# A change to a kernel

A Trainium2 kernel in raw Bass. Each change is traced through the code before it is run; then its result is given, and at the end why.

## The inputs

From the reference program:

~~~python
D_MODEL = 1024
BATCH = 1
SEQ = 1024
DEPTH = 2
BLOCK = 128
ROPE_THETA = 500000.0
ROPE_FRACTION = 4
EPS = 1e-6
CONV_CH = 512
CONV_K = 3
DIFF_HEADS = 4
DIFF_DK = 64
DIFF_DV = 128
SWA_Q_HEADS = 16
SWA_KV_HEADS = 4
SWA_HEAD_DIM = 64
SWA_WINDOW = 128
MEM_LEN = 256
XATTN_HEADS = 4
XATTN_HEAD_DIM = 128
N_GROUPS = 4
EXPERTS_PER_GROUP = 8
N_EXPERTS = N_GROUPS * EXPERTS_PER_GROUP
TOP_K = 2
EXPERT_HIDDEN = 512
A_IN = 3 * CONV_CH
DIFF_QK = DIFF_HEADS * 2 * DIFF_DK
B_IN = 2 * DIFF_QK + DIFF_HEADS * DIFF_DV
HYB_IN = A_IN + B_IN
HYB_OUT = CONV_CH + DIFF_HEADS * DIFF_DV
SWA_QW = SWA_Q_HEADS * SWA_HEAD_DIM
SWA_KVW = SWA_KV_HEADS * SWA_HEAD_DIM
SWA_IN = SWA_QW + 2 * SWA_KVW
XATTN_W = XATTN_HEADS * XATTN_HEAD_DIM
kernel_name = "hybrid_conv_diffattn_swa_sink_xmem_hmoe"
_drawn_inputs = setup_inputs
def setup_inputs(seed: int = 0) -> dict:
    key = jax.random.key(seed)
    ks = iter(jax.random.split(key, 32))
    n_even = (DEPTH + 1) // 2
    n_odd = DEPTH // 2
    f32 = jnp.float32
    def nrm(shape, scale):
        return jax.random.normal(next(ks), shape, f32) * scale
    def gain(shape):
        return 1.0 + 0.05 * jax.random.normal(next(ks), shape, f32)
    D = D_MODEL
    return {
        "x": nrm((BATCH, SEQ, D), 1.0),
        "mem": nrm((BATCH, MEM_LEN, D), 1.0),
        "mem_norm": gain((D,)),
        "mem_w_kv": nrm((D, 2 * XATTN_W), D ** -0.5),
        "norm_mix": gain((DEPTH, D)),
        "norm_xattn": gain((DEPTH, D)),
        "norm_ffn": gain((DEPTH, D)),
        "hyb_w_in": nrm((n_even, D, HYB_IN), D ** -0.5),
        "hyb_conv_w": nrm((n_even, CONV_K, CONV_CH), CONV_K ** -0.5),
        "diff_lambda": nrm((n_even, 4, DIFF_DK), 0.1),
        "diff_subln": gain((n_even, DIFF_DV)),
        "hyb_w_out": nrm((n_even, HYB_OUT, D), HYB_OUT ** -0.5),
        "swa_w_qkv": nrm((n_odd, D, SWA_IN), D ** -0.5),
        "swa_b_qkv": nrm((n_odd, SWA_IN), 0.02),
        "swa_sinks": nrm((n_odd, SWA_Q_HEADS), 0.5),
        "swa_w_out": nrm((n_odd, SWA_QW, D), SWA_QW ** -0.5),
        "swa_b_out": nrm((n_odd, D), 0.02),
        "xattn_w_q": nrm((DEPTH, D, XATTN_W), D ** -0.5),
        "xattn_w_o": nrm((DEPTH, XATTN_W, D), XATTN_W ** -0.5),
        "moe_w_group": nrm((DEPTH, D, N_GROUPS), D ** -0.5),
        "moe_b_group": nrm((DEPTH, N_GROUPS), 0.01),
        "moe_w_router": nrm((DEPTH, D, N_EXPERTS), D ** -0.5),
        "moe_b_router": nrm((DEPTH, N_EXPERTS), 0.01),
        "moe_w_gate_up": nrm((DEPTH, N_EXPERTS, D, 2 * EXPERT_HIDDEN), D ** -0.5),
        "moe_w_down": nrm((DEPTH, N_EXPERTS, EXPERT_HIDDEN, D), EXPERT_HIDDEN ** -0.5),
        "final_norm": gain((D,)),
    }
def setup_inputs(seed=0):
    import zlib
    import numpy as np
    out = dict(_drawn_inputs(seed))
    spreads = {}
    factors = {'norm_xattn': 3.13, 'swa_sinks': 5.827, 'moe_b_group': 3.819, 'moe_b_router': 3.401}
    for name, (base, spread) in spreads.items():
        noise = np.random.default_rng([zlib.crc32(name.encode()), seed]).standard_normal(out[name].shape)
        drawn = base * np.exp(spread * noise) if base else spread * noise
        out[name] = __import__('jax').numpy.asarray(drawn.astype(out[name].dtype))
    for name, factor in factors.items():
        out[name] = (out[name] * factor).astype(out[name].dtype)
    return out
~~~

## The kernel

This version passes the check below. Parts that the changes do not touch are left out, as marked.

~~~python
import math
from contextlib import ExitStack
import concourse.bass as bass
from concourse import mybir
P = 128
ALU = mybir.AluOpType
ACT = mybir.ActivationFunctionType
F32 = mybir.dt.float32
BF16 = mybir.dt.bfloat16
U32 = mybir.dt.uint32
I32 = mybir.dt.int32
AX = mybir.AxisListType.X
D = 1024
S = 1024
KD = D // P
NB = S // P
# ... lines 17 to 22 left out
EH = 512
# ... lines 24 to 34 left out
V_CONV = V_GAIN + 7 * KD
V_SUBLN = V_CONV + 3 * 4
# ... lines 37 to 43 left out
def build(nc, x, mem, mem_norm, mem_w_kv, norm_mix, norm_xattn, norm_ffn, hyb_w_in, hyb_conv_w,
# ... lines 45 to 48 left out
    with ctx:
        def sb(name, shape, dt=F32):
            return ctx.enter_context(nc.sbuf_tensor(name, shape, dt))
        phase = []
        def sem(name, keep=False):
            s = nc.alloc_semaphore(name=name)
            if not keep:
                phase.append(s)
            return s
        credits = []
        def loop_sem(name, credit):
            s = sem(name)
            credits.append((s, credit))
            return s
        def give_credits(sp):
            for s, credit in credits:
                sp.sem_inc(s, credit)
            credits.clear()
# ... lines 67 to 70 left out
        xs = sb("xs", [P, NB, D])
        hT = sb("hT", [P, KD, S])
        yT = sb("yT", [P, KD, S])
        W = sb("W", [P, 14336])
        prob = sb("prob", [P, 2048])
        probT = sb("probT", [P, 1024])
        qk = sb("qk", [P, 3, S])
        raw = sb("raw", [P, S])
        tmp = sb("tmp", [P, S])
        val = sb("val", [P, 1024])
        rope = sb("rope", [P, 2, S])
# ... lines 82 to 93 left out
        conv_w = vecs[:, V_CONV:V_SUBLN].rearrange("p (t b) -> p t b", t=3)
# ... lines 95 to 97 left out
        neg_lam = sb("neg_lam", [P, 1])
# ... lines 99 to 104 left out
        nmax = sb("nmax", [P, 2, 4])
        psum_ = sb("psum_", [P, 2, 4])
        rsum = sb("rsum", [P, 2, 4])
        ratio = sb("ratio", [P, 2])
# ... lines 109 to 115 left out
        pairs = [ctx.enter_context(nc.psum_tensor(f"pair{i}", [P, 1024], F32)) for i in range(3)]
        A, B, C = (t[:, :] for t in pairs)
        pO = ctx.enter_context(nc.psum_tensor("pO", [P, 512], F32))
        pU = ctx.enter_context(nc.psum_tensor("pU", [P, 512], F32))
        h_dram = nc.dram_tensor("h_rows", [S, D], F32, kind="Internal").ap()
        y_dram = nc.dram_tensor("y_rows", [NT_MAX * TS, D], F32, kind="Internal").ap()
        slot = [W[:, 1024 * b:1024 * (b + 1)].rearrange("p (k n) -> p k n", k=KD) for b in range(6)]
        w_out = W[:, 6144:14336].rearrange("p (k n) -> p k n", k=KD)
# ... lines 124 to 127 left out
        s_wo = [sem(f"out_weights_loaded{i}", keep=True) for i in range(4)]
# ... lines 129 to 195 left out
        def stream(name, nblk, src, gain, feed, kin=0, w_ready=None, bias=None, dst=hT, rows=False,
# ... lines 197 to 215 left out
            with nc.Block() as block:
                @block.sync
                def _(sp):
                    if final:
                        sp.dma_start(gbc, final_norm.partition_broadcast(P)).then_inc(gfin, 16)
                    if bias is not None:
                        sp.dma_start(bbc, bias.partition_broadcast(P)).then_inc(gfin, 16)
# ... lines 223 to 251 left out
                def _(act):
                    for c in range(nblk):
                        if feed == "load":
                            act.wait_ge(s_x if src is xs else s_mem, 16 * (nblk))
# ... lines 256 to 259 left out
                        nc.scalar.activation(tmp[:, :], src[:, c, :], ACT.Square,
                                             accum_out=ssum[:, c:c + 1]).then_inc(ss_done, 1)
# ... lines 262 to 311 left out
                            nc.vector.tensor_tensor(fin[c % 2], xn[c % 2], gbc, ALU.mult).then_inc(fin_done, 1)
                    if not final:
                        evacuate(nblk - 1)
                @block.tensor
                def _(pe):
                    def transposes(c):
                        pe.wait_ge(xn_done, c + 1)
                        for h in range(2):
                            if c:
                                pe.wait_ge(ev_done, 2 * (c - 1) + h + 1)
                            for b in range(4):
                                k = 4 * h + b
                                ins = nc.tensor.transpose(C[:, k * P:(k + 1) * P],
# ... lines 325 to 331 stand in the diff
                                pe.wait_ge(x_done, c - 1)
                            for h in range(2):
                                for k in range(kin):
                                    ins = nc.tensor.matmul((A, B)[c % 2][:, 512 * h:512 * h + 512],
                                                           yT[:, k, c * P:(c + 1) * P],
                                                           w_out[:, k, 512 * h:512 * h + 512],
                                                           start=(k == 0), stop=(k == kin - 1))
                                ins.then_inc(pr_done, 1)
                            if c and not final:
                                transposes(c - 1)
                        elif not final:
                            transposes(c)
                    if feed == "project" and not final:
                        transposes(nblk - 1)
        def memory_kv():
            mm_done = sem("memkv_product")
            with nc.Block() as block:
                @block.tensor
                def _(pe):
                    pe.wait_ge(s_kv, 16)
                    for h in range(XH):
                        for k in range(KD):
                            ins = nc.tensor.matmul((A, B)[h // 2][:, 512 * (h % 2):512 * (h % 2) + MEM], w_out[:, k, h * P:(h + 1) * P],
                                                   memT[:, k, :], start=(k == 0), stop=(k == KD - 1))
                        ins.then_inc(mm_done, 1)
                    for m in range(MB):
                        for k in range(KD):
                            ins = nc.tensor.matmul(C[:, 512 * m:512 * m + 512], memT[:, k, m * P:(m + 1) * P],
                                                   w_out[:, k, 512:1024], start=(k == 0), stop=(k == KD - 1))
                        ins.then_inc(mm_done, 1)
                @block.scalar
                def _(act):
                    for h in range(XH):
                        act.wait_ge(mm_done, h + 1)
                        nc.scalar.activation(memK[:, h, :], (A, B)[h // 2][:, 512 * (h % 2):512 * (h % 2) + MEM], ACT.Copy)
                    for m in range(MB):
# ... lines 368 to 427 stand in the diff
                                                   raw[:, 512 * n:512 * n + 512], start=True, stop=True)
                        ins.then_inc(swapped, 1)
                    def scores(j, n):
# ... lines 431 to 446 stand in the diff
                                ins.then_inc(turned0, 1)
                        if n > 3:
# ... lines 449 to 596 stand in the diff
                        nc.vector.tensor_scalar(msq[:, :], ssum[:, :], 1.0 / P, EPS, ALU.mult,
                                                ALU.add).then_inc(sub_step, 1)
# ... lines 599 to 604 stand in the diff
            w_loaded = [sem(f"win_w{b}_loaded") for b in range(NBLK)]
            product = [loop_sem(f"win_product{b}", 1) for b in range(NBLK)]
            vb_loaded = sem("win_v_bias_loaded")
            raw_done = loop_sem("win_raw", 5)
            swapped = loop_sem("win_swapped", 5)
            rope_step = loop_sem("win_rope_step", 15)
            v_added = loop_sem("win_v_added", 1)
            scored = loop_sem("win_scores", NS)
            max_step = loop_sem("win_max_step", NS)
            maxed = loop_sem("win_max", NS)
            sunk = loop_sem("win_sink_difference", NS)
            exped = loop_sem("win_exp", NS)
            sunk_e = loop_sem("win_sink_exp", NS)
            summed = loop_sem("win_sum", NS)
            inverted = loop_sem("win_reciprocal", NS)
            turned0 = loop_sem("win_probT_psum_low", NS)
            turned1 = loop_sem("win_probT_psum_high", NS)
            copied0 = loop_sem("win_probT_low_copied", NS)
            copied1 = loop_sem("win_probT_high_copied", NS)
            weighed = loop_sem("win_pv", NS)
            scaled = loop_sem("win_o_scaled", NS)
            o_turned = loop_sem("win_oT_psum", NS)
            o_stored = loop_sem("win_oT_stored", NS)
            passed = sem("win_passed")
            w_src = swa_w_qkv[0].rearrange("(k p) n -> p k n", p=P)
            flat = [W[:, 1024 * b:1024 * (b + 1)] for b in range(6)]
            Q = [qk[:, 0, :], qk[:, 1, :], qk[:, 2, :], flat[3]]
            Kz = [flat[4], flat[5]]
# ... lines 633 to 643 left out
            with nc.Block() as block:
                @block.sync
                def _(sp):
                    give_credits(sp)
                    with sp.Fori(1, 3) as j:
                        for b in range(NBLK):
                            sp.wait_ge(product[(b + 3) % 6], j + 1 if b >= 3 else j)
                            sp.sem_inc(passed, 1)
                            if b == V_:
                                sp.dma_start(slot[b % 3], w_src[:, :, bass.ds((j - 1) * P + 1280, P)]
                                             ).then_inc(w_loaded[b], 16)
                                sp.wait_ge(turned1, j * NS)
                                sp.sem_inc(passed, 1)
                                sp.dma_start(vbias, vectors[:, bass.ds((j - 1) * P + V_VB, P)]
                                             ).then_inc(vb_loaded, 16)
                            elif b == K_:
                                sp.dma_start(slot[b % 3], w_src[:, :, bass.ds((j - 1) * P + 1024, P)]
                                             ).then_inc(w_loaded[b], 16)
                            else:
                                for h in range(2):
                                    sp.dma_start(slot[b % 3][:, :, 64 * h:64 * h + 64],
                                                 w_src[:, :, bass.ds((j - 1) * 512 + 256 * h + 64 * b, 64)]
                                                 ).then_inc(w_loaded[b], 16)
                    load_out_matrix(swa_w_out[0], 2)(sp)
                @block.tensor
                def _(pe):
                    def project(j, b):
                        pe.wait_ge(w_loaded[b], j * (16 if b == K_ else 32))
                        for n in range(2):
                            for k in range(KD):
                                ins = nc.tensor.matmul((A, B)[b % 2][:, 512 * n:512 * n + 512], slot[b % 3][:, k, :],
                                                       hT[:, k, 512 * n:512 * n + 512],
                                                       start=(k == 0), stop=(k == KD - 1))
                        ins.then_inc(product[b], 1)
                    def swap_halves(j, t):
                        pe.wait_ge(raw_done, j * 5 + t + 1)
                        pe.wait_ge(rope_step, j * 15 + 3 * t - 1)
# ... lines 681 to 683 left out
                        ins.then_inc(swapped, 1)
                    def scores(j, s):
                        n, g, w = s // 2, s % 2, width(s)
                        pe.wait_ge(exped, at(j, s - 2))
# ... lines 688 to 694 left out
                        ins.then_inc(scored, 1)
                    def turn(j, s):
                        pe.wait_ge(exped, at(j, s))
                        for r in range(4):
                            if r == 0:
                                pe.wait_ge(copied0, at(j, s - 1))
                            if r == 2:
                                pe.wait_ge(copied1, at(j, s - 1))
# ... lines 703 to 705 left out
                            if r % 2:
                                ins.then_inc((turned0, turned1)[r // 2], 1)
                    def weigh(j, s):
                        n, g, nb = s // 2, s % 2, width(s) // P
                        pe.wait_ge(scaled, at(j, s - 1))
                        for r in range(4):
                            if r % 2 == 0:
                                pe.wait_ge((copied0, copied1)[r // 2], at(j, s))
# ... lines 714 to 717 left out
                        ins.then_inc(weighed, 1)
                    def turn_out(j, s):
                        pe.wait_ge(scaled, at(j, s))
                        pe.wait_ge(o_stored, at(j, s - 1))
# ... lines 722 to 758 left out
                def _(act):
                    def exps(j, s):
                        w, i = width(s), s % 2
                        act.wait_ge(maxed, at(j, s))
                        act.wait_ge((turned0, turned1)[1], at(j, s - 2))
                        act.wait_ge(inverted, at(j, s - 2))
                        for r in range(4):
                            ins = nc.scalar.activation(PR[i][:, r, 0:w], SC[i][:, r, 0:w], ACT.Exp,
                                                       bias=nmax[:, i, r:r + 1], accum_out=psum_[:, i, r:r + 1])
                        ins.then_inc(exped, 1)
                        act.wait_ge(sunk, at(j, s))
                        nc.scalar.activation(sinkx[:, 2 + i, :], sinkx[:, i, :], ACT.Exp).then_inc(sunk_e, 1)
# ... lines 771 to 776 left out
                    with act.Fori(1, 3) as j:
                        for t in range(5):
# ... lines 779 to 781 left out
                            bias = k_bias[:, bass.ds(j - 1, 1)] if t == K_ else q_bias[:, bass.ds(4 * (j - 1) + t, 1)]
                            nc.scalar.activation(raw[:, :], (A, B)[t % 2], ACT.Identity, bias=bias,
                                                 scale=1.0 if t == K_ else 0.125).then_inc(raw_done, 1)
# ... lines 785 to 798 left out
                def _(dve):
                    def maxima(j, s):
                        w, i, g = width(s), s % 2, s % 2
                        dve.wait_ge(scored, at(j, s))
                        dve.wait_ge(exped, at(j, s - 2))
                        nc.vector.tensor_reduce(nmax[:, i, :], SC[i][:, :, 0:w], AX, ALU.max,
                                                negate=True).then_inc(max_step, 1)
                        dve.wait_ge(max_step, at(j, s))
                        nc.vector.tensor_tensor(nmax[:, i, :], nmax[:, i, :],
                                                sinks[:, 1, bass.ds(8 * (j - 1) + 4 * g, 4)],
                                                ALU.min).then_inc(maxed, 1)
                        dve.wait_ge(maxed, at(j, s))
                        dve.wait_ge(sunk_e, at(j, s - 2))
                        nc.vector.tensor_tensor(sinkx[:, i, :], nmax[:, i, :],
                                                sinks[:, 0, bass.ds(8 * (j - 1) + 4 * g, 4)],
                                                ALU.add).then_inc(sunk, 1)
                    nc.vector.memset(Kz[0][64:128, :], 0.0)
                    nc.vector.memset(Kz[1][0:64, :], 0.0)
                    with dve.Fori(1, 3) as j:
                        for t in range(5):
                            parts = [(Kz[0], 0, 64), (Kz[1], 64, 128)] if t == K_ else [(Q[t], 0, P)]
# ... lines 820 to 916 left out
                    def project(j, b, pair):
                        pe.wait_ge(w_loaded[b], (j * 16 + 16) * (2 if windowed and b == 2 else 1))
                        for n in range(2):
                            for k in range(KD):
                                ins = nc.tensor.matmul(pair[:, 512 * n:512 * n + 512], slot[b][:, k, :],
                                                       hT[:, k, 512 * n:512 * n + 512],
                                                       start=(k == 0), stop=(k == KD - 1))
                        ins.then_inc(product[b], 1)
# ... lines 925 to 1315 left out
        def experts(l, w_gu, w_dn):
# ... lines 1317 to 1327 left out
            passed = sem(n_ + "_passed")
# ... lines 1329 to 1338 left out
            with nc.Block() as block:
# ... lines 1340 to 1352 left out
                def _(pool):
                    def gather(at, i, register):
                        nc.gpsimd.tensor_copy(icol[0:TS, i:i + 1], slots[0:TS, bass.ds(at, 1)]).then_inc(idx_ready, 1)
                        pool.wait_ge(idx_ready, at + 3)
                        if register:
                            pool.sem_inc(passed, 1)
# ... lines 1359 to 1369 left out
                    for u in range(2):
                        pool.wait_ge(gathered[u], n * 16 + 16)
                        pool.sem_inc(passed, 1)
                @block.tensor
                def _(pe):
# ... lines 1375 to 1383 left out
                    with pe.Fori(1, rounds(pe) + 1) as r:
                        for u in range(2):
# ... lines 1386 to 1389 left out
                            for f in range(4):
                                for i in range(2):
                                    for k in range(KD):
                                        c0 = i * EH + f * P
# ... lines 1394 to 1408 left out
                def _(act):
                    n = rounds(act)
                    with act.Fori(1, n + 1) as r:
                        for u in range(2):
# ... lines 1413 to 1420 left out
                            nc.scalar.activation(ysb[u][0:TS, 0:512], Y[0][0:TS, :], ACT.Copy).then_inc(y0, 1)
# ... lines 1422 to 1425 left out
                    for u in range(2):
                        act.wait_ge(stored[u], n * 16 + 16)
                        act.sem_inc(passed, 1)
# ... lines 1429 to 1452 left out
        def load_out_matrix(w, i):
            def go(sp):
                k = w.shape[0] // P
                sp.dma_start(w_out[:, 0:k, :], w.rearrange("(k p) n -> p k n", p=P)).then_inc(s_wo[i], 16)
            return go
        setup()
        end_phase()
        stream("memory", MB, memx, 0, "load", dst=memT)
        end_phase()
        memory_kv()
        end_phase()
        def rows_cleared(sp):
            sp.wait_ge(s_zero, 16 * XT)
        stream("in0", NB, xs, 1, "load", preload=rows_cleared)
# ... lines 1467 to 1478 stand in the diff
        end_phase()
        experts(0, *expert_w0)
        end_phase()
        stream("moe0_in", NB, xs, 4, "combine")
# ... lines 1483 to 1494 stand in the diff
        end_phase()
        experts(1, *expert_w1)
        end_phase()
        stream("moe1_in", NB, xs, 6, "combine", final=True)
        end_phase()
_INS = ["x", "mem", "mem_norm", "mem_w_kv", "norm_mix", "norm_xattn", "norm_ffn", "hyb_w_in",
        "hyb_conv_w", "diff_lambda", "diff_subln", "hyb_w_out", "swa_w_qkv", "swa_b_qkv", "swa_sinks",
        "swa_w_out", "swa_b_out", "xattn_w_q", "xattn_w_o", "moe_w_group", "moe_b_group",
        "moe_w_router", "moe_b_router", "moe_w_gate_up", "moe_w_down", "final_norm"]
def shape_constants():
    import numpy as np
    f = np.float32
    inv = f(500000.0) ** (-np.arange(0, 16, 2, dtype=f) / f(16))
    ang = (np.arange(S, dtype=f)[:, None] * inv.astype(f)[None, :]).astype(f)
    cos, sin = np.cos(ang).T.astype(f), np.sin(ang).T.astype(f)
    rope = np.zeros((P, 2, S), f)
    rope[:, 0] = 1.0
    swap = np.zeros((P, P), f)
    for h in (0, 64):
        rope[h:h + 8, 0] = rope[h + 8:h + 16, 0] = cos
        rope[h:h + 8, 1], rope[h + 8:h + 16, 1] = -sin, sin
# ... lines 1516 to 1527 left out
def small_vectors(a):
# ... lines 1529 to 1537 left out
    rows = [np.reshape(a["diff_lambda"][0], (1, 256)), np.reshape(a["swa_sinks"][0], (1, 16)),
            np.reshape(b[1280:1536], (1, 256))]
    return np.ascontiguousarray(np.concatenate(by_p + [np.repeat(r, P, axis=0) for r in rows], axis=1))
def kernel(**inputs):
# ... lines 1542 to 1549 left out
    for name, a in given:
        arrays[f"in_{name}_dram"] = a
        args.append(nc.dram_tensor(f"in_{name}_dram", a.shape, mybir.dt.from_np(a.dtype),
                                   kind="ExternalInput").ap())
# ... lines 1554 to 1557 left out
~~~

## The check

Each version is built for the chip and then run in the instruction-level simulator with its race detector on. The run must end, and the outputs must be finite and agree with the reference within bounds. A version can fail by a data race, a semaphore race, a deadlock, NaN or inf, wrong values, a read of memory that it has not written, or a refusal by the build. The simulator fills memory that was never written with NaN and refuses most reads of bytes that still belong to an earlier tile.

## Change 1, to the kernel above

~~~diff
--- before.py
+++ after.py
@@ -325,7 +325,7 @@
                                                           xn[c % 2][:, k * P:(k + 1) * P], ident[:])
                             ins.then_inc(tr_done, 1)
                     if feed == "project":
-                        pe.wait_ge(w_ready, 16)
+                        pe.wait_ge(*w_ready)
                     for c in range(nblk):
                         if feed == "project":
                             if c >= 2:
@@ -368,60 +368,80 @@
                         act.wait_ge(mm_done, XH + m + 1)
                         nc.scalar.activation(memV[:, m, :], C[:, 512 * m:512 * m + 512], ACT.Copy)
         def hybrid():
-            W_C, W_U, W_B, W_Q, W_K, W_V = range(6)
+            W_Q, W_K, W_V, W_C, W_U, W_B = range(6)
             col0 = {W_B: 0, W_C: CONV_CH, W_U: 2 * CONV_CH, W_Q: 1536, W_K: 2048, W_V: 2560}
             w_in = hyb_w_in[0].rearrange("(k p) n -> p k n", p=P)
             w_loaded = [sem(f"hyb_w{b}_loaded") for b in range(6)]
-            product = [sem(f"hyb_product{b}") for b in range(6)]
-            c_copied = sem("hyb_c_copied")
-            cu_done = sem("hyb_cu_done")
-            conv_step = sem("hyb_conv_step")
-            gated = sem("hyb_gated")
-            raw_done = sem("hyb_raw")
-            swapped = sem("hyb_swapped")
-            rope_step = sem("hyb_rope_step")
-            v_copied = sem("hyb_v_copied")
-            scored = sem("hyb_scores")
-            maxed = sem("hyb_max")
-            exped = sem("hyb_exp")
-            ratio_step = sem("hyb_ratio_step")
-            combined = sem("hyb_combined")
-            turned0 = sem("hyb_probT_low")
-            turned1 = sem("hyb_probT_high")
-            copied0 = sem("hyb_probT_low_copied")
-            copied1 = sem("hyb_probT_high_copied")
-            weighed = sem("hyb_pv")
-            o_copied = sem("hyb_o_copied")
-            sub_step = sem("hyb_subln_step")
-            sub_rstd = sem("hyb_subln_rstd")
-            o_turned = sem("hyb_oT_psum")
-            o_stored = sem("hyb_oT_copied")
+            product = [loop_sem(f"hyb_product{b}", 1) for b in range(6)]
+            raw_done = loop_sem("hyb_raw", 2)
+            swapped = loop_sem("hyb_swapped", 2)
+            rope_step = loop_sem("hyb_rope_step", 6)
+            v_copied = loop_sem("hyb_v_copied", 1)
+            chunk = loop_sem("hyb_conv_chunk", 12)
+            c_copied = loop_sem("hyb_c_copied", 4)
+            cu_done = loop_sem("hyb_cu_done", 4)
+            tapped = loop_sem("hyb_conv_tap", 12)
+            gated = loop_sem("hyb_gated", 4)
+            scored = loop_sem("hyb_scores", 16)
+            maxed = loop_sem("hyb_max", 16)
+            exped = loop_sem("hyb_exp", 16)
+            ratio_step = loop_sem("hyb_ratio_step", 16)
+            combined = loop_sem("hyb_combined", 8)
+            turned0 = loop_sem("hyb_probT_low", 8)
+            turned1 = loop_sem("hyb_probT_high", 4)
+            copied0 = loop_sem("hyb_probT_low_copied", 8)
+            copied1 = loop_sem("hyb_probT_high_copied", 4)
+            weighed = loop_sem("hyb_pv", 8)
+            o_copied = loop_sem("hyb_o_copied", 8)
+            sub_step = loop_sem("hyb_subln_step", 4)
+            sub_rstd = loop_sem("hyb_subln_rstd", 1)
+            o_turned = loop_sem("hyb_oT_psum", 2)
+            o_stored = loop_sem("hyb_oT_copied", 2)
             passed = sem("hyb_passed")
-            gc, gu = prob[:, 0:1024], prob[:, 1024:2048]
+            CH = 256
+            conv = raw[:, :]
+            gu = w_out[:, KD - 1, :]
+            Kz = [qk[:, 1, :], qk[:, 2, :]]
             ofull = tmp[:, :].rearrange("p (n e) -> p n e", n=NB)
-            osq = raw[:, :].rearrange("p (n e) -> p n e", n=NB)
+            osq = prob[:, 0:1024].rearrange("p (n e) -> p n e", n=NB)
             vv = val[:, :].rearrange("p (n e) -> p n e", n=NB)
+            FIRST, BEHIND = 2, (1, 1, 1, 1, 1, 1, 1, 2)
+            assert FIRST + 1 + sum(BEHIND) == 12
+            def chunk_at(n):
+                return FIRST + 1 + sum(BEHIND[:n])
             with nc.Block() as block:
                 @block.sync
                 def _(sp):
-                    with sp.Fori(0, 4) as j:
+                    give_credits(sp)
+                    with sp.Fori(1, 5) as j:
                         for b in range(6):
-                            col = j * P + col0[b]
                             sp.wait_ge(product[b], j)
-                            if col0[b] == 0:
-                                sp.sem_inc(passed, 1)
-                            sp.dma_start(slot[b], w_in[:, :, bass.ds(col, P)]).then_inc(w_loaded[b], 16)
-                    sp.dma_start(w_out, hyb_w_out[0].rearrange("(k p) n -> p k n", p=P)).then_inc(s_wo[0], 16)
+                            sp.sem_inc(passed, 1)
+                            sp.dma_start(slot[b], w_in[:, :, bass.ds((j - 1) * P + col0[b], P)]
+                                         ).then_inc(w_loaded[b], 16)
+                    wo = hyb_w_out[0].rearrange("(k p) n -> p k n", p=P)
+                    sp.dma_start(w_out[:, 0:KD - 1, :], wo[:, 0:KD - 1, :]).then_inc(s_wo[0], 16)
+                    sp.wait_ge(gated, 4 * 5)
+                    sp.dma_start(w_out[:, KD - 1, :], wo[:, KD - 1, :]).then_inc(s_wo[0], 16)
                 @block.tensor
                 def _(pe):
                     def project(j, b, pair):
-                        pe.wait_ge(w_loaded[b], j * 16 + 16)
+                        pe.wait_ge(w_loaded[b], j * 16)
                         for n in range(2):
                             for k in range(KD):
                                 ins = nc.tensor.matmul(pair[:, 512 * n:512 * n + 512], slot[b][:, k, :],
                                                        hT[:, k, 512 * n:512 * n + 512],
                                                        start=(k == 0), stop=(k == KD - 1))
                         ins.then_inc(product[b], 1)
+                    def project_chunk(j, i):
+                        q, kind = i // 3, i % 3
+                        b = (W_C, W_U, W_B)[kind]
+                        pe.wait_ge(w_loaded[b], j * 16)
+                        pe.wait_ge((gated, c_copied, cu_done)[kind], j * 4 + q + (1 if kind else 0))
+                        for k in range(KD):
+                            ins = nc.tensor.matmul(pU[:, 0:CH], slot[b][:, k, :], hT[:, k, q * CH:(q + 1) * CH],
+                                                   start=(k == 0), stop=(k == KD - 1))
+                        ins.then_inc(chunk, 1)
                     def swap_halves():
                         for n in range(2):
                             ins = nc.tensor.matmul(C[:, 512 * n:512 * n + 512], rot[:],
@@ -431,16 +451,18 @@
                         w = (n + 1) * P
                         for m in range(2):
                             pair = (A, B)[m]
-                            if n:
-                                pe.wait_ge(exped, j * 16 + 2 * (n - 1) + m + 1)
+                            pe.wait_ge(exped, j * 16 + 2 * (n - 1) + m + 1)
                             for f in range(0, w, 512):
                                 f1 = min(w, f + 512)
-                                nc.tensor.matmul(pair[:, f:f1], qk[64 * m:64 * m + 64, 0, n * P:(n + 1) * P],
-                                                 qk[64 * m:64 * m + 64, 1, f:f1], start=True, stop=f1 != w)
+                                nc.tensor.matmul(pair[:, f:f1], qk[:, 0, n * P:(n + 1) * P],
+                                                 Kz[m][:, f:f1], start=True, stop=f1 != w)
                             nc.tensor.matmul(pair[:, w - P:w], ident_b[:], mask_b[:, 1, :],
                                              start=False, stop=True).then_inc(scored, 1)
                     def turn(j, n):
                         pe.wait_ge(combined, j * 8 + n + 1)
+                        pe.wait_ge(copied0, j * 8 + n)
+                        if n > 3:
+                            pe.wait_ge(copied1, j * 4 + n - 4)
                         for b in range(n + 1):
                             ins = nc.tensor.transpose(C[:, b * P:(b + 1) * P], prob[:, b * P:(b + 1) * P], ident[:])
                             if b == min(n, 3):
@@ -449,148 +471,195 @@
                             ins.then_inc(turned1, 1)
                     def weigh(j, n):
                         pe.wait_ge(copied0, j * 8 + n + 1)
-                        if n > 3:
-                            pe.wait_ge(copied1, j * 4 + n - 3)
-                        if n:
-                            pe.wait_ge(o_copied, j * 8 + n)
+                        pe.wait_ge(o_copied, j * 8 + n)
                         for b in range(n + 1):
+                            if b == 4:
+                                pe.wait_ge(copied1, j * 4 + n - 3)
                             ins = nc.tensor.matmul(pO[:, 0:P], probT[:, b * P:(b + 1) * P], vv[:, b, :],
                                                    start=(b == 0), stop=(b == n))
                         ins.then_inc(weighed, 1)
-                    with pe.Fori(0, 4) as j:
+                    with pe.Fori(1, 5) as j:
                         pe.wait_ge(exped, j * 16)
-                        project(j, W_C, A)
-                        project(j, W_U, B)
-                        pe.wait_ge(c_copied, j + 1)
-                        project(j, W_B, A)
-                        pe.wait_ge(cu_done, j + 1)
-                        project(j, W_Q, B)
-                        pe.wait_ge(gated, j + 1)
-                        project(j, W_K, A)
+                        project(j, W_Q, A)
+                        project(j, W_K, B)
                         pe.wait_ge(o_stored, j * 2)
                         pe.wait_ge(raw_done, j * 2 + 1)
                         swap_halves()
-                        pe.wait_ge(w_loaded[W_V], j * 16 + 16)
+                        pe.wait_ge(w_loaded[W_V], j * 16)
                         for n in range(NB):
                             for k in range(KD):
-                                ins = nc.tensor.matmul(B[:, n * P:(n + 1) * P], hT[:, k, n * P:(n + 1) * P],
+                                ins = nc.tensor.matmul(A[:, n * P:(n + 1) * P], hT[:, k, n * P:(n + 1) * P],
                                                        slot[W_V][:, k, :], start=(k == 0), stop=(k == KD - 1))
                         ins.then_inc(product[W_V], 1)
                         pe.wait_ge(rope_step, j * 6 + 2)
                         pe.wait_ge(raw_done, j * 2 + 2)
                         swap_halves()
+                        for i in range(FIRST):
+                            project_chunk(j, i)
                         pe.wait_ge(rope_step, j * 6 + 6)
                         pe.wait_ge(v_copied, j + 1)
                         scores(j, 0)
+                        project_chunk(j, FIRST)
                         for n in range(NB):
                             turn(j, n)
                             if n + 1 < NB:
                                 scores(j, n + 1)
                             weigh(j, n)
+                            for i in range(BEHIND[n]):
+                                project_chunk(j, chunk_at(n) + i)
+                        for b in (W_C, W_U, W_B):
+                            pe.sem_inc(product[b], 1)
                         pe.wait_ge(sub_step, j * 4 + 4)
+                        pe.wait_ge(copied1, j * 4 + 4)
+                        pe.wait_ge(copied0, j * 8 + 8)
                         for b in range(NB):
                             ins = nc.tensor.transpose(C[:, b * P:(b + 1) * P], ofull[:, b, :], ident[:])
                             if b % 4 == 3:
                                 ins.then_inc(o_turned, 1)
                 @block.scalar
                 def _(act):
-                    with act.Fori(0, 4) as j:
-                        act.wait_ge(product[W_C], j + 1)
-                        nc.scalar.activation(gc, A, ACT.Copy).then_inc(c_copied, 1)
+                    def c_chunk(j, i):
+                        if i % 3 == 0:
+                            q = i // 3
+                            act.wait_ge(chunk, j * 12 + i + 1)
+                            act.wait_ge(rope_step, j * 6 + 4)
+                            act.wait_ge(swapped, j * 2 + 2)
+                            nc.scalar.activation(conv[:, q * CH:(q + 1) * CH], pU[:, 0:CH],
+                                                 ACT.Copy).then_inc(c_copied, 1)
+                    def exps(j, n):
+                        w = (n + 1) * P
+                        for m in range(2):
+                            act.wait_ge(maxed, j * 16 + 2 * n + m + 1)
+                            if m == 0:
+                                act.wait_ge(turned0, j * 8 + n)
+                                act.wait_ge(combined, j * 8 + n)
+                                if n > 4:
+                                    act.wait_ge(turned1, j * 4 + n - 4)
+                            nc.scalar.activation(prob[:, 1024 * m:1024 * m + w], (A, B)[m][:, 0:w],
+                                                 ACT.Exp, bias=nmax[:, 0, m:m + 1],
+                                                 accum_out=psum_[:, 0, m:m + 1]).then_inc(exped, 1)
+                    with act.Fori(1, 5) as j:
                         act.wait_ge(product[W_Q], j + 1)
-                        act.wait_ge(sub_step, j * 4)
-                        nc.scalar.activation(raw[:, :], B, ACT.Copy, scale=0.125).then_inc(raw_done, 1)
+                        act.wait_ge(gated, j * 4)
+                        nc.scalar.activation(raw[:, :], A, ACT.Copy, scale=0.125).then_inc(raw_done, 1)
                         act.wait_ge(product[W_K], j + 1)
                         act.wait_ge(rope_step, j * 6 + 1)
                         act.wait_ge(swapped, j * 2 + 1)
-                        nc.scalar.activation(raw[:, :], A, ACT.Copy).then_inc(raw_done, 1)
+                        nc.scalar.activation(raw[:, :], B, ACT.Copy).then_inc(raw_done, 1)
                         act.wait_ge(product[W_V], j + 1)
-                        nc.scalar.activation(val[:, :], B, ACT.Copy).then_inc(v_copied, 1)
-                        act.wait_ge(gated, j + 1)
+                        nc.scalar.activation(val[:, :], A, ACT.Copy).then_inc(v_copied, 1)
+                        for i in range(FIRST):
+                            c_chunk(j, i)
+                        act.wait_ge(sub_step, j * 4)
+                        act.wait_ge(turned1, j * 4)
+                        exps(j, 0)
+                        c_chunk(j, FIRST)
                         for n in range(NB):
-                            w = (n + 1) * P
-                            for m in range(2):
-                                act.wait_ge(maxed, j * 16 + 2 * n + m + 1)
-                                if n and m == 0:
-                                    act.wait_ge(turned0, j * 8 + n)
-                                    if n > 4:
-                                        act.wait_ge(turned1, j * 4 + n - 4)
-                                nc.scalar.activation(prob[:, 1024 * m:1024 * m + w], (A, B)[m][:, 0:w],
-                                                     ACT.Exp, bias=nmax[:, 0, m:m + 1],
-                                                     accum_out=psum_[:, 0, m:m + 1]).then_inc(exped, 1)
                             act.wait_ge(turned0, j * 8 + n + 1)
-                            if n:
-                                act.wait_ge(weighed, j * 8 + n)
-                            w0 = min(w, 512)
+                            act.wait_ge(weighed, j * 8 + n)
+                            w0 = min((n + 1) * P, 512)
                             nc.scalar.activation(probT[:, 0:w0], C[:, 0:w0], ACT.Copy).then_inc(copied0, 1)
+                            if n + 1 < NB:
+                                exps(j, n + 1)
+                            for i in range(BEHIND[n]):
+                                c_chunk(j, chunk_at(n) + i)
                         for h in range(2):
                             act.wait_ge(o_turned, j * 2 + h + 1)
                             nc.scalar.activation(
-                                yT[:, bass.ds(j + 4, 1), 512 * h:512 * h + 512].rearrange("p a n -> p (a n)"),
+                                yT[:, bass.ds(j + 3, 1), 512 * h:512 * h + 512].rearrange("p a n -> p (a n)"),
                                 C[:, 512 * h:512 * h + 512], ACT.Copy, scale=subln[:, 0:1]).then_inc(o_stored, 1)
                 @block.gpsimd
                 def _(pool):
-                    with pool.Fori(0, 4) as j:
+                    with pool.Fori(1, 5) as j:
                         pool.wait_ge(sub_step, j * 4 + 3)
                         nc.gpsimd.tensor_tensor(rstd[:, :], msq[:, :], mhalf[:, :], ALU.pow).then_inc(sub_rstd, 1)
                 @block.vector
                 def _(dve):
-                    with dve.Fori(0, 4) as j:
-                        dve.wait_ge(product[W_U], j + 1)
-                        dve.wait_ge(c_copied, j + 1)
-                        nc.vector.tensor_tensor(gu, gc, B, ALU.mult).then_inc(cu_done, 1)
-                        dve.wait_ge(cu_done, j + 1)
-                        def tap(t):
-                            return conv_w[:, t, bass.ds(j, 1)]
-                        nc.vector.tensor_scalar(gc, gu, tap(2), None, ALU.mult).then_inc(conv_step, 1)
-                        dve.wait_ge(conv_step, j * 3 + 1)
-                        nc.vector.scalar_tensor_tensor(gc[:, 1:S], gu[:, 0:S - 1], tap(1), gc[:, 1:S],
-                                                       ALU.mult, ALU.add).then_inc(conv_step, 1)
-                        dve.wait_ge(conv_step, j * 3 + 2)
-                        nc.vector.scalar_tensor_tensor(gc[:, 2:S], gu[:, 0:S - 2], tap(0), gc[:, 2:S],
-                                                       ALU.mult, ALU.add).then_inc(conv_step, 1)
-                        dve.wait_ge(conv_step, j * 3 + 3)
-                        dve.wait_ge(product[W_B], j + 1)
-                        nc.vector.tensor_tensor(yT[:, bass.ds(j, 1), :].rearrange("p a n -> p (a n)"),
-                                                gc, A, ALU.mult).then_inc(gated, 1)
-                        for t in range(2):
+                    def ub_chunk(j, i):
+                        q, kind = i // 3, i % 3
+                        c0, c1 = q * CH, (q + 1) * CH
+                        if kind == 1:
+                            dve.wait_ge(chunk, j * 12 + i + 1)
+                            dve.wait_ge(c_copied, j * 4 + q + 1)
+                            dve.wait_ge(gated, j * 4 + q)
+                            nc.vector.tensor_tensor(gu[:, c0:c1], conv[:, c0:c1], pU[:, 0:CH],
+                                                    ALU.mult).then_inc(cu_done, 1)
+                            dve.wait_ge(cu_done, j * 4 + q + 1)
+                            nc.vector.tensor_scalar(conv[:, c0:c1], gu[:, c0:c1], conv_w[:, 2, bass.ds(j - 1, 1)],
+                                                    None, ALU.mult).then_inc(tapped, 1)
+                            for t in (1, 2):
+                                lo = max(c0, t)
+                                dve.wait_ge(tapped, j * 12 + 3 * q + t)
+                                nc.vector.scalar_tensor_tensor(conv[:, lo:c1], gu[:, lo - t:c1 - t],
+                                                               conv_w[:, 2 - t, bass.ds(j - 1, 1)],
+                                                               conv[:, lo:c1], ALU.mult, ALU.add
+                                                               ).then_inc(tapped, 1)
+                        if kind == 2:
+                            dve.wait_ge(chunk, j * 12 + i + 1)
+                            dve.wait_ge(tapped, j * 12 + 3 * q + 3)
+                            nc.vector.tensor_tensor(
+                                yT[:, bass.ds(j - 1, 1), c0:c1].rearrange("p a n -> p (a n)"),
+                                conv[:, c0:c1], pU[:, 0:CH], ALU.mult).then_inc(gated, 1)
+                    def maxima(j, n):
+                        for m in range(2):
+                            dve.wait_ge(scored, j * 16 + 2 * n + m + 1)
+                            dve.wait_ge(exped, j * 16 + 2 * n + m - 1)
+                            nc.vector.tensor_reduce(nmax[:, 0, m:m + 1], (A, B)[m][:, 0:(n + 1) * P], AX, ALU.max,
+                                                    negate=True).then_inc(maxed, 1)
+                    def combine(j, n):
+                        w = (n + 1) * P
+                        dve.wait_ge(exped, j * 16 + 2 * n + 2)
+                        dve.wait_ge(o_copied, j * 8 + n)
+                        nc.vector.reciprocal(rsum[:, 0, 0:2], psum_[:, 0, 0:2]).then_inc(ratio_step, 1)
+                        dve.wait_ge(ratio_step, j * 16 + 2 * n + 1)
+                        nc.vector.tensor_scalar(ratio[:, 0:1], psum_[:, 0, 0:1], rsum[:, 0, 1:2],
+                                                neg_lam[:, 0:1], ALU.mult, ALU.mult).then_inc(ratio_step, 1)
+                        dve.wait_ge(ratio_step, j * 16 + 2 * n + 2)
+                        nc.vector.scalar_tensor_tensor(prob[:, 0:w], prob[:, 1024:1024 + w], ratio[:, 0:1],
+                                                       prob[:, 0:w], ALU.mult, ALU.add).then_inc(combined, 1)
+                    nc.vector.memset(Kz[0][64:128, :], 0.0)
+                    nc.vector.memset(Kz[1][0:64, :], 0.0)
+                    with dve.Fori(1, 5) as j:
+                        for t, parts in enumerate([[(qk[:, 0, :], 0, P)], [(Kz[0], 0, 64), (Kz[1], 64, 128)]]):
                             dve.wait_ge(raw_done, j * 2 + t + 1)
-                            nc.vector.tensor_tensor(qk[:, t, :], raw[:, :], rope[:, 0, :],
-                                                    ALU.mult).then_inc(rope_step, 1)
-                            if t == 0:
-                                dve.wait_ge(o_stored, j * 2)
-                            else:
-                                dve.wait_ge(rope_step, j * 6 + 3)
+                            dve.wait_ge(scored, j * 16)
+                            for dst, lo, hi in parts:
+                                ins = nc.vector.tensor_tensor(dst[lo:hi, :], raw[lo:hi, :], rope[lo:hi, 0, :], ALU.mult)
+                            ins.then_inc(rope_step, 1)
+                            dve.wait_ge(rope_step, j * 6 + 3 * t)
+                            dve.wait_ge(o_turned, j * 2)
                             dve.wait_ge(swapped, j * 2 + t + 1)
                             nc.vector.tensor_tensor(tmp[:, :], C, rope[:, 1, :], ALU.mult).then_inc(rope_step, 1)
                             dve.wait_ge(rope_step, j * 6 + 3 * t + 2)
-                            nc.vector.tensor_tensor(qk[:, t, :], qk[:, t, :], tmp[:, :],
-                                                    ALU.add).then_inc(rope_step, 1)
+                            for dst, lo, hi in parts:
+                                ins = nc.vector.tensor_tensor(dst[lo:hi, :], dst[lo:hi, :], tmp[lo:hi, :], ALU.add)
+                            ins.then_inc(rope_step, 1)
+                        for i in range(FIRST):
+                            ub_chunk(j, i)
                         dve.wait_ge(rope_step, j * 6 + 6)
+                        maxima(j, 0)
+                        combine(j, 0)
+                        ub_chunk(j, FIRST)
                         for n in range(NB):
                             w = (n + 1) * P
-                            for m in range(2):
-                                dve.wait_ge(scored, j * 16 + 2 * n + m + 1)
-                                nc.vector.tensor_reduce(nmax[:, 0, m:m + 1], (A, B)[m][:, 0:w], AX, ALU.max,
-                                                        negate=True).then_inc(maxed, 1)
-                            dve.wait_ge(exped, j * 16 + 2 * n + 2)
-                            dve.wait_ge(o_copied, j * 8 + n)
-                            nc.vector.reciprocal(rsum[:, 0, 0:2], psum_[:, 0, 0:2]).then_inc(ratio_step, 1)
-                            dve.wait_ge(ratio_step, j * 16 + 2 * n + 1)
-                            nc.vector.tensor_scalar(ratio[:, 0:1], psum_[:, 0, 0:1], rsum[:, 0, 1:2],
-                                                    neg_lam[:, 0:1], ALU.mult, ALU.mult).then_inc(ratio_step, 1)
-                            dve.wait_ge(ratio_step, j * 16 + 2 * n + 2)
-                            nc.vector.scalar_tensor_tensor(prob[:, 0:w], prob[:, 1024:1024 + w], ratio[:, 0:1],
-                                                           prob[:, 0:w], ALU.mult, ALU.add).then_inc(combined, 1)
                             if n > 3:
                                 dve.wait_ge(turned1, j * 4 + n - 3)
                                 dve.wait_ge(weighed, j * 8 + n)
                                 nc.vector.tensor_copy(probT[:, 512:w], C[:, 512:w]).then_inc(copied1, 1)
+                            if n + 1 < NB:
+                                maxima(j, n + 1)
                             dve.wait_ge(weighed, j * 8 + n + 1)
                             nc.vector.tensor_scalar(ofull[:, n, :], pO[:, 0:P], rsum[:, 0, 0:1], None,
                                                     ALU.mult).then_inc(o_copied, 1)
+                            if n + 1 < NB:
+                                combine(j, n + 1)
+                                for i in range(BEHIND[n]):
+                                    ub_chunk(j, chunk_at(n) + i)
                         dve.wait_ge(o_copied, j * 8 + 8)
+                        dve.wait_ge(turned0, j * 8 + 8)
                         nc.vector.tensor_tensor(osq, ofull, ofull, ALU.mult).then_inc(sub_step, 1)
+                        for i in range(BEHIND[NB - 1] - 1):
+                            ub_chunk(j, chunk_at(NB - 1) + i)
                         dve.wait_ge(sub_step, j * 4 + 1)
                         nc.vector.tensor_reduce(ssum[:, :], osq, AX, ALU.add).then_inc(sub_step, 1)
                         dve.wait_ge(sub_step, j * 4 + 2)
@@ -599,6 +668,7 @@
                         dve.wait_ge(sub_rstd, j + 1)
                         nc.vector.tensor_tensor(ofull, ofull, rstd[:, :].unsqueeze(2).broadcast_to([P, NB, P]),
                                                 ALU.mult).then_inc(sub_step, 1)
+                        ub_chunk(j, 11)
         def window_attention():
             NBLK, NS = 6, 2 * NB
             K_, V_ = 4, 5
@@ -1467,12 +1537,12 @@
         end_phase()
         hybrid()
         end_phase()
-        stream("mix0", NB, xs, 2, "project", kin=KD, w_ready=s_wo[0])
+        stream("mix0", NB, xs, 2, "project", kin=KD, w_ready=(s_wo[0], 32))
         end_phase()
         short_attention("cross0", False, xattn_w_q[0].rearrange("(k p) n -> p k n", p=P),
                         load_out_matrix(xattn_w_o[0], 1), 2, XH)
         end_phase()
-        stream("att0", NB, xs, 3, "project", kin=4, w_ready=s_wo[1], rows=True)
+        stream("att0", NB, xs, 3, "project", kin=4, w_ready=(s_wo[1], 16), rows=True)
         end_phase()
         expert_w0 = [[sem(f"moe0_{w}_loaded{i}", keep=True) for i in range(2)] for w in ("gate_up", "down")]
         router(0, *expert_w0)
@@ -1483,12 +1553,12 @@
         end_phase()
         window_attention()
         end_phase()
-        stream("mix1", NB, xs, 5, "project", kin=KD, w_ready=s_wo[2], bias=swa_b_out[0])
+        stream("mix1", NB, xs, 5, "project", kin=KD, w_ready=(s_wo[2], 16), bias=swa_b_out[0])
         end_phase()
         short_attention("cross1", False, xattn_w_q[1].rearrange("(k p) n -> p k n", p=P),
                         load_out_matrix(xattn_w_o[1], 3), 2, XH)
         end_phase()
-        stream("att1", NB, xs, 6, "project", kin=4, w_ready=s_wo[3], rows=True)
+        stream("att1", NB, xs, 6, "project", kin=4, w_ready=(s_wo[3], 16), rows=True)
         end_phase()
         expert_w1 = [[sem(f"moe1_{w}_loaded{i}", keep=True) for i in range(2)] for w in ("gate_up", "down")]
         router(1, *expert_w1)
~~~

### Trace

1. Hunks in order.
 - `stream`: `pe.wait_ge(*w_ready)` now takes a (semaphore, value) pair, and the call sites pass 32, 16, 16, 16.
 - `hybrid` head: the slots are renumbered Q=0, K=1, V=2, C=3, U=4, B=5. Semaphores become `loop_sem` with credits; `chunk` and `tapped` are new and `conv_step` goes. `conv` aliases `raw`, `gu` aliases `w_out[:, 7, :]`, `osq` aliases `prob[:, 0:1024]`, and `Kz` aliases `qk` rows 1 and 2.
 - Sync: credits, `Fori(1, 5)`, and `w_out` loaded in two pieces.
 - PE: `project_chunk` into `pU[:, 0:256]`, zero-padded K, V into A, chunks between attention steps, and `pe.sem_inc(product[b], 1)` for C, U, B.
 - ACT, Pool, DVE: the same work reordered, with chunk helpers.

2. Do the credits fit? At j=1 sync meets `wait_ge(product[b], 1)` with its own credit. PE's first increment follows `w_loaded[b] >= 16`, whose DMA is issued after `give_credits`. ACT and DVE first increment after PE results, and Pool first waits for `sub_step >= 7`. Per-trip increments are product 1, raw 2, swapped 2, rope 6, chunk 12, c/cu/gated 4 each, tapped 12, scored/maxed/exped 16, ratio 16, combined 8, turned0 8, turned1 4, sub_step 4, o_turned 2. Every credit matches.

3. Chunk schedule: 0 and 1 come first, 2 follows `scores(0)`, then 3..9 behind n=0..6, and 10, 11 behind n=7. `2 + 1 + 9 = 12`.
 `pU` is one bank. Chunk 3q waits for `gated >= 4j+q`, chunk 3q+1 for `c_copied >= 4j+q+1`, and chunk 3q+2 for `cu_done >= 4j+q+1`. Each names the last reader of `pU`, so overwriting and bank sharing are closed.

4. Can the chunks deadlock? n=0: PE chunk 3 needs `gated 4j+1`, from DVE `ub_chunk(2)` after `combine(0)`; its input chunk 2 precedes `turn(0)`. n=1: chunk 4 needs `c_copied 4j+2`, from ACT after `exps(1)`. n=2: chunk 5 needs `cu_done 4j+2`, from DVE `ub_chunk(4)` after `combine(2)`, which needs `exps(2)`. n=7: chunk 11 needs `ub_chunk(10)`, which DVE runs after `osq`; `osq` needs `turned0 >= 8j+8`, already issued. DVE then finishes `sub_step` through Pool, and PE transposes. No cycle appears.

5. `conv` on `raw`: ACT writes after `rope_step >= 6j+4` (the cosine product of K read `raw`) and `swapped >= 2j+2` (PE read it). The next trip's Q copy waits for `gated >= 4j`. The taps wait at 12j+3q+1 and +2, and the gate at +3. For q=1 the tap t=2 reads `gu[254:510]`, whose left part was written in q=0. For q=0, `lo` is 1 and 2. The convolution values agree with the removed code.

6. `gu` is W columns 13312 to 14335, while the slots end at 6144. Sync loads `w_out[:, 0:7]` early and piece 7 after `gated >= 20`, which is 4 + 16. Both pieces add 16 and the consumer waits for 32, the full total.

7. `prob`: `exps(j,n)` waits for `turned0`, `combined >= 8j+n`, and for n>4 `turned1 >= 4j+n-4`. Is `osq` early for transposes b=4..7 of `turn(7)`? `turned0` covers only b=0..3, but at n=7 DVE has already waited for `turned1 >= 4j+4`. The next trip's `exps(0)` waits for `sub_step >= 4j`.

8. A, B and C. V goes into A after `raw_done >= 2j+1`, scores after `v_copied >= j+1`. `turn(n)` waits for `copied0 >= 8j+n` and `copied1 >= 4j+n-4`. The final transposes wait for both at their totals, and swap 1 waits for `o_stored >= 2j`. Low and high halves of C are different banks, so ACT and DVE copies do not meet.

9. `tmp`/`ofull`: the sine product waits for `o_turned >= 2j`. `nmax` is rewritten after `exped >= 16j+2n+m-1`, exactly the matching earlier exp. `rsum` waits for `o_copied`; `ratio` is covered because `exped(n)` follows `combined >= 8j+n`. `rstd` is ordered by `sub_step`.

10. `Kz`: halves 64:128 of row 1 and 0:64 of row 2 are zeroed once and never written again. K values fill the other halves after `scored >= 16j`. The operands start together at 0 or 64, and PE reads after `rope_step >= 6j+6`, so K=128 adds zeros. The first score product has no unwritten bytes.

11. Slot reload. `project` attaches its increment to the last matmul. The new lines are
 `for b in (W_C, W_U, W_B): pe.sem_inc(product[b], 1)`, directly after chunk 11. Are the matmuls complete then? The Trainium skill's PSUM page says that the sequencer only waits for earlier instructions to be dispatched, and an increment on a sequencer instruction is no completion signal.
 For slot C the last reader is chunk 9, and for U chunk 10. PE's wait for `cu_done >= 4j+4` before chunk 11 proves both complete, so these slots are safe.
 For slot B, chunk 11's eight 256-column matmuls read `slot[5]`, and nothing on PE waits for `chunk` before the increment.

12. Does another wait save slot B? In trip 2 sync waits for product Q, K, V, C and U at 2, then B at 2, and issues the DMA into `slot[5]`. Q, K and V were met earlier, C and U come from the same bare increments, and intervening DMAs are issued without completion waits. `gated` proves chunk 11 done, but sync waits for it only after the loop. So the trip 1 read and the trip 2 DMA write are ordered only by the bare increment. Other printed bare increments give credits or follow a wait on the same queue, as `pool.sem_inc(passed, 1)` does.

13. Weighing: counts, aliases, banks and values close. The one open place is `slot[W_B]`, present on trips 1 to 3. DMA latency may keep bytes from being hit, and a detector that treats the bare increment as in-order completion would accept it. By the stated hardware rule it is an unordered read and write of SBUF, so a data race is forecast, with real doubt about the detector's treatment.

Verdict before the run: it fails with a data race (chance of passing: 45 in 100).

### Result

The version failed with a data race.

~~~text
RaceCondition: Single-core race (core 0)
WRITE(W) without proper synchronization with prior op READ(W) which is PE instruction #429, but this WRITE is only synchronized with PE instructions through #428. The current op is SDMA packets on HWDGE queue of SP (qSPDynamicHW) engines 0,1,2,3,4,5,6,7,8,9,10,11,12,13,14,15 (#30 on engine 0).
Prior Instruction I-1113 :  PE Matmult wait:S[hyb_cu_done]>=R[PE_tmp_1094] out=[dt.float32@pU_set:[[512, 128], [1, 256]]] in=[dt.float32@hT_set+768:[[8192, 128], [1, 256]], dt.float32@W_set+5120:[[14336, 128], [1, 128]]] start_tensor_calc=True stop_tensor_calc=False tile_size=(128, 128) tile_position=(0, 0) 
Current Instruction I-636 :  SP DMACopy out=[dt.float32@W_set+5120:[[14336, 128], [128, 8], [1, 128]], R64[SP_bcreg0_lo:SP_bcreg0_hi]] in=[dt.float32@in_hyb_w_in_dram_set:R[SP_tmp_634][[3072, 128], [393216, 8], [1, 128]], R64[SP_bcreg0_lo:SP_bcreg0_hi]] queue=qSPDynamicHW mode=Copy oob_is_err=True cce_op=AluOpType.bypass single_packet=False ant_dge_precooked=True  update:S[hyb_w5_loaded]+=16
~~~

## Trying a fix

Step 11 found it, and step 12 showed no other cover: PE #429 is chunk 11's first matmul (`hT_set+768`, q = 3; `W_set+5120`, `slot[5]`). PE needs a wait on `chunk` ahead of the bare increments, including those for C and U.

~~~diff
--- before.py
+++ after.py
@@ -508,4 +508,5 @@
                             for i in range(BEHIND[n]):
                                 project_chunk(j, chunk_at(n) + i)
+                        pe.wait_ge(chunk, j * 12 + 12)
                         for b in (W_C, W_U, W_B):
                             pe.sem_inc(product[b], 1)
~~~

`chunk` starts at its credit of 12 and gains 12 a trip on last matmuls, so 12j+12 is reached only when chunk 11 is complete. The bare increments then stand behind that wait, and the DMA into `slot[5]` is ordered after every read. Nothing on other engines has to move for PE to pass, so no deadlock is added. The remaining risk is a fault in trips 2 to 4 that this race hid; the recounted waits there close. Chance of passing: 88 in 100.

The patched version passed the check.

The run confirms that `pe.wait_ge(chunk, j * 12 + 12)` ends the race, and the check finds no second fault in later trips; the patched version was not run on a chip. The patch cures the fault. It gives up PE issuing past chunk 11 before that chunk completes. "including those for C and U" asks too much: by step 11, `cu_done` already covers those slots. No other printed place needs mending.

## Why change 1 failed

The deciding rule is on the Trainium skill's PSUM page: a sequencer increment waits only until earlier engine instructions are dispatched. The earlier code was safe because `project` ends in `ins.then_inc(product[b], 1)`, which puts the increment on the last matmul that reads the slot. A chip is exposed too: the DMA could replace weights still being read. No run shows whether it would hit.

The trace in hindsight. The forecast was right, at 45 in 100 for passing. Steps 11 and 12 decided it, and both hold.

The result settles the doubt in step 13: the detector does not take a PE `sem_inc` as completion of the matmuls before it. It also fits step 11's finding that slots C and U are covered. The patched version leaves the chunk schedule, the aliases and the credits of steps 2 to 10 as they were, and it passes with them.

To carry over. When a change replaces an increment attached to an engine instruction, as here to the last matmul, by a bare `sem_inc`, find the last instruction that uses the buffer which it releases, and ask which completion wait, ahead of the increment or at the consumer, covers that very instruction.
